# A change to a kernel

A Trainium2 kernel in Tile. Each change is traced through the code before it is run; then its result is given, and at the end why.

## The inputs

From the reference program:

~~~python
D_MODEL = 2048
BATCH = 1
SEQ = 256
DEPTH = 1
N_HEADS_A = 16
D_LAT = 256
D_HEAD_A = 128
D_ATTN = N_HEADS_A * D_HEAD_A
N_HEADS_IDX = 16
D_IDX = 64
TOPK_MAX = 256
Q_BLOCK = 128
D_RNN = 2048
N_BLK_RNN = 16
D_BLK_RNN = D_RNN // N_BLK_RNN
CONV_W = 4
LRU_C = 8.0
N_BUCKETS = 32
MAX_DIST = 128
ALPHA = (2 * DEPTH) ** 0.25
BETA = (8 * DEPTH) ** -0.25
LN_EPS = 1e-5
IN_SIZES = (N_HEADS_A * D_LAT, D_LAT, D_ATTN, N_HEADS_IDX * D_IDX, D_IDX, N_HEADS_IDX,
            D_RNN, D_RNN, D_MODEL, D_MODEL)
D_IN = sum(IN_SIZES)
SPLIT_POINTS = tuple(int(v) for v in np.cumsum(IN_SIZES)[:-1])
kernel_name = "hybrid_dsa_rglru_gated_deepnorm"
_drawn_inputs = setup_inputs
def setup_inputs(seed: int = 0) -> dict:
    key = jax.random.key(seed)
    ks = jax.random.split(key, 18)
    f32 = jnp.float32
    nrm = lambda k, shape, s: jax.random.normal(k, shape, f32) * s
    u = jax.random.uniform(ks[9], (DEPTH, D_RNN), f32, 0.9, 0.999)
    p = u ** (1.0 / LRU_C)
    lru_lambda = jnp.log(p) - jnp.log1p(-p)
    return {
        "x": jax.random.normal(ks[0], (BATCH, SEQ, D_MODEL), f32),
        "w_in": nrm(ks[1], (DEPTH, D_MODEL, D_IN), D_MODEL ** -0.5),
        "kv_norm_g": 1.0 + nrm(ks[2], (DEPTH, D_LAT), 0.02),
        "w_uv": nrm(ks[3], (DEPTH, N_HEADS_A, D_LAT, D_HEAD_A), D_LAT ** -0.5),
        "w_branch_a": nrm(ks[4], (DEPTH, D_ATTN, D_MODEL), BETA * D_ATTN ** -0.5),
        "conv_w": nrm(ks[5], (DEPTH, CONV_W, D_RNN), CONV_W ** -0.5),
        "conv_b": nrm(ks[6], (DEPTH, D_RNN), 0.02),
        "w_gate_a": nrm(ks[7], (DEPTH, N_BLK_RNN, D_BLK_RNN, D_BLK_RNN), D_BLK_RNN ** -0.5),
        "b_gate_a": nrm(ks[8], (DEPTH, D_RNN), 0.02),
        "w_gate_x": nrm(ks[10], (DEPTH, N_BLK_RNN, D_BLK_RNN, D_BLK_RNN), D_BLK_RNN ** -0.5),
        "b_gate_x": nrm(ks[11], (DEPTH, D_RNN), 0.02),
        "lru_lambda": lru_lambda,
        "w_branch_b": nrm(ks[12], (DEPTH, D_RNN, D_MODEL), BETA * D_RNN ** -0.5),
        "rel_bias": nrm(ks[13], (N_BUCKETS, N_HEADS_A), 0.5),
        "w_out": nrm(ks[14], (DEPTH, D_MODEL, D_MODEL), BETA * D_MODEL ** -0.5),
        "ln_g": 1.0 + nrm(ks[15], (DEPTH, D_MODEL), 0.02),
        "ln_b": nrm(ks[16], (DEPTH, D_MODEL), 0.02),
    }
def setup_inputs(seed=0):
    import zlib
    import numpy as np
    out = dict(_drawn_inputs(seed))
    spreads = {}
    factors = {'kv_norm_g': 8.0,
     'conv_b': 59.504,
     'w_gate_a': 32.112,
     'b_gate_a': 64.0,
     'b_gate_x': 64.0,
     'lru_lambda': 29.464,
     'rel_bias': 6.067,
     'ln_g': 7.535,
     'ln_b': 7.967,
     'w_gate_x': 8.0}
    for name, (base, spread) in spreads.items():
        noise = np.random.default_rng([zlib.crc32(name.encode()), seed]).standard_normal(out[name].shape)
        drawn = base * np.exp(spread * noise) if base else spread * noise
        out[name] = __import__('jax').numpy.asarray(drawn.astype(out[name].dtype))
    for name, factor in factors.items():
        out[name] = (out[name] * factor).astype(out[name].dtype)
    return out
~~~

## The kernel

This version passes the check below. Parts that the changes do not touch are left out, as marked.

~~~python
import math
from contextlib import ExitStack
import numpy as np
import concourse.bass as bass
import concourse.tile as tile
from concourse import mybir
from concourse._compat import with_exitstack
from concourse.masks import make_identity
F32 = mybir.dt.float32
F32R = mybir.dt.float32r
AF = mybir.ActivationFunctionType
OP = mybir.AluOpType
PSUM = bass.MemoryType.PSUM
DRAM = bass.MemoryType.DRAM
P = 128
T = 256
DM = 2048
KT = DM // P
# ... lines 19 to 38 left out
A_Q = A_K + DI
NA = A_Q + 4 * P
VL = 512
HG = 4
SLAB = HG * VL
CHUNKS = ("ga", "ba", "gb", "bb")
def col_jobs():
    jobs = [("qi", i) for i in range(4, 8)]
    jobs += [("ag", i) for i in range(16)]
    jobs += [("q", i) for i in range(2 * NH)]
# ... lines 49 to 69 stand in the diff
    return steps[:1] if i == 3 else steps[i - 4:i - 3] if i > 4 else []
def ticks(job):
    return 16 if job[0] in CHUNKS else 4
class Rows:
    def __init__(self, parts):
        self.parts = parts
    def __getitem__(self, key):
        p, k, c = key
        if isinstance(k, slice):
            e = k.start // (KT // 2)
            return self.parts[e][p, k.start - e * (KT // 2):k.stop - e * (KT // 2), c]
        return self.parts[k // (KT // 2)][p, k % (KT // 2), c]
@with_exitstack
def layer(ctx, tc, ar, out):
    nc = tc.nc
    jobs = col_jobs()
    at, end = {}, 0
# ... lines 87 to 92 stand in the diff
    wpool = ctx.enter_context(pool("wpool"))
    big = ctx.enter_context(pool("big"))
    ev = ctx.enter_context(pool("ev"))
    psum = ctx.enter_context(tc.tile_pool(name="psum", bufs=1, space=PSUM))
    dram = ctx.enter_context(tc.tile_pool(name="dram", bufs=1, space=DRAM))
    ctx.enter_context(tc.manual_schedule())
    def f(ap):
        return ap.bitcast(F32)
    def hi_of(hi, src):
        nc.scalar.activation(hi, src, AF.Copy)
    def lo_of(lo, src, hi):
        nc.vector.tensor_sub(lo, src, f(hi))
    accs, auxs = [0, 1, 2, 3], [4, 5, 6, 7]
    def bank(n, name):
        return psum.tile([P, 512], F32, name=name, tag=f"bank{n}", bufs=1)
    def acc_tile(name):
        accs.append(accs.pop(0))
        return bank(accs[-1], name)
    def aux_tile(name):
        auxs.append(auxs.pop(0))
        return bank(auxs[-1], name)
# ... lines 114 to 121 left out
    def spawn(t, gen):
        agenda.setdefault(t, []).append(gen)
    def tick(t):
        for gen in agenda.pop(t, []):
            try:
                wait = next(gen)
            except StopIteration:
                continue
            spawn(t + (wait or 1), gen)
    zero = const.tile([P, P], mybir.dt.bfloat16, name="zero")
    nc.vector.memset(zero, 0.0)
    one = const.tile([P, 1], F32, name="one")
    nc.vector.memset(one, 1.0)
    nc.scalar.activation(one, one, AF.Copy)
    eps = const.tile([P, 1], F32, name="eps")
    nc.vector.memset(eps, EPS)
    ident = const.tile([P, P], F32, name="ident")
    make_identity(nc, ident)
    params = const.tile([P, 8, 16], F32, name="params")
    causal = const.tile([P, 2, T], F32, name="causal", tag="causal", bufs=1)
    mask = const.tile([P, 2, T], F32, name="mask")
    kvg = const.tile([P, DL], F32, name="kvg")
    relb = const.tile([P, P], F32, name="relb")
    c8 = const.tile([P, 16], F32, name="c8")
    nc8 = const.tile([P, 16], F32, name="nc8")
    xs = Rows([big.tile([P, KT // 2, 2 * T], F32R, name=f"xs{e}", tag=f"xs{e}", bufs=1) for e in range(2)])
    dv = dram.tile([NH, VL], F32, name="dv")
    dz = [dram.tile([P, HG, VL], F32, name=f"dz{g}") for g in range(NH // HG)]
    tiles = [job for job in jobs if job[0] not in CHUNKS]
    halves, where = [], {}
    for job in jobs:
        if job[0] == "q" and job[1] % 8 == 4:
            where["uv", job[1] // 8] = len(halves)
            halves.append(("wuv", job[1] // 8, 0))
        for pc in range(8 if job[0] in CHUNKS else 2):
            step = seven(job) and (seven(job)[0], seven(job)[1][pc])
            if step and step[1] is not None:
                where[step] = len(halves)
                halves += [(step[0] + e, step[1], 0) for e in "ab"]
            where[job, pc] = len(halves)
            halves.append(("w" + job[0], job[1], pc) if job[0] in CHUNKS else ("wt", tiles.index(job), pc))
        if job[0] == "q":
# ... lines 164 to 172 stand in the diff
    st = {"load": 0, "split": 0}
    def load_to(n):
        while st["load"] < min(n, len(halves)):
            i = st["load"]
            kind, a, s = halves[i]
            st["load"] += 1
            if kind in ("s1b", "s2b", "t1b") or kind in ("j2", "j4") and a % 2:
                continue
            if kind == "s1a":
                nc.sync.dma_start(form[a], ar["wgb"][0, 4 + a // 2, :, a % 2, :])
            if kind == "t1a":
                if a == 0:
                    t2.append(big.tile([P, KT // 2, 2 * T], F32, name="t2", tag="xs0", bufs=1))
                nc.sync.dma_start(t2[0][:, a, :], ar["wbb"][1, 4 + a // 2, :, a % 2, :])
            raw = wpool.tile([P, 1024], F32, name=f"raw{i}", tag="raw", bufs=4)
            raws[i] = raw
            if kind == "t2":
                nc.sync.dma_start(raw[:, :512], ar["wbb"][0, 4 + a // 2, :, a % 2, :])
                continue
            if kind == "wt":
                src = ar["wt"][a, :, s * 8:(s + 1) * 8, :].rearrange("p k c -> p (k c)")
            elif kind == "j1":
                src = ar["wj"][a].rearrange("p k c -> p (k c)")
            elif kind in ("j2", "j3", "j4"):
                src = {"j2": ar["wgb"][3, 4 + a // 2], "j3": ar["wga"][2, a], "j4": ar["wga"][2, 4 + a // 2]}[kind]
                src = src.rearrange("p k c -> p (k c)")
            elif kind in ("s1a", "s2a"):
                src = ar["ws"][a + (8 if kind == "s2a" else 0)].rearrange("p k c -> p (k c)")
            elif kind == "t1a":
                src = ar["wbp"][a].rearrange("p k c -> p (k c)")
            elif kind == "t3":
                src = ar["wbb"][1, 4 + a].rearrange("p k c -> p (k c)")
            else:
                src = ar[kind][a, s].rearrange("p k c -> p (k c)")
            nc.sync.dma_start(raw, src)
    form = {}
    t2 = []
    def sums(i):
        kind, k, _ = halves[i]
        if kind in ("j2", "j4") and k % 2:
            i = next(n for n in reversed(range(i)) if halves[n][:2] == (kind, k - 1))
# ... lines 214 to 226 left out
        if kind == "t2":
            return nc.vector.tensor_sub(raw[:, 512:], t2[0][:, k, :], raw[:, :512])
        nc.vector.tensor_sub(raw[:, 512:], raw[:, 512:], raw[:, :512])
        if kind == "t1a":
            return nc.vector.tensor_sub(t2[0][:, k, :], t2[0][:, k, :], raw[:, 512:])
        nc.vector.tensor_sub(form[k], form[k], raw[:, 512:])
    def split_to(n):
        while st["split"] < min(n, len(halves)):
            i = st["split"]
            kind, k, _ = halves[i]
            follower = halves[i + 1][0] if i + 1 < len(halves) else None
            if follower in ("s1a", "t1a"):
                load_to(i + 2)
                sums(i + 1)
            load_to(i + 1)
            if NZ <= i < NZ + 4:
                raw = raws.pop(i)
                pieces = []
                for e in range(2):
                    late = i == NZ + 3 and e == 1
                    hi, lo = slot(f"wh{i}_{e}", late=late), slot(f"wl{i}_{e}", late=late)
# ... lines 248 to 250 left out
                    pieces.append((hi, lo))
                parts[i] = pieces
            else:
                if kind in ("s1b", "t1b"):
                    raw = raws.pop(i - 1)
                    v2 = form[k] if kind == "s1b" else t2[0][:, k, :]
                    nc.vector.tensor_sub(raw[:, 512:], v2, raw[:, :512])
                    src = [(slice(0, 512), v2), (slice(512, 1024), raw[:, 512:])]
                elif kind == "j1":
                    src = [(slice(0, 512), raws.pop(i)[:, :512]), (slice(512, 1024), form[k])]
                elif kind in ("j2", "j4"):
                    n = i if k % 2 == 0 else next(n for n in reversed(range(i)) if halves[n][:2] == (kind, k - 1))
                    raw = raws.pop(n) if k % 2 else raws[n]
# ... lines 264 to 266 left out
                else:
                    raw = raws[i] if kind in ("s1a", "t1a") else raws.pop(i)
# ... lines 269 to 277 left out
                parts[i] = (hi, lo)
            if follower in ("j1", "j2", "j3", "j4", "t2"):
                load_to(i + 2)
                sums(i + 1)
            st["split"] += 1
# ... lines 283 to 285 left out
    def mm6(o, pairs):
        n = len(pairs)
        for i, ((sh, sl), (mh, ml)) in enumerate(pairs):
# ... lines 289 to 298 left out
    with pool("pha", side="right") as pha:
# ... lines 300 to 311 left out
        def split_a(k):
            xr, wr = ins[k]
            hi_of(xs[:, k, :T], xr)
            lo_of(xs[:, k, T:], xr, xs[:, k, :T])
# ... lines 316 to 387 left out
    def post_a():
# ... lines 389 to 391 left out
        tmp = idx.tile([P, 3, 2], F32, name="rt")
# ... lines 393 to 438 left out
    def scores(i):
# ... lines 440 to 447 left out
        for g in range(2):
            rl.append(idx.tile([P, 2 * T], F32, name=f"rl{i}_{g}", tag="rl", bufs=4))
# ... lines 450 to 515 left out
    def values(g):
        i = where["uv", g]
        split_to(i + 5)
        load_to(i + 9)
        hi, lo = parts.pop(i)
# ... lines 521 to 524 left out
        split_to(i + 6)
        load_to(i + 10)
        def post():
            hi = att.tile([P, 2, 4 * P], F32R, name=f"vh{g}", tag="vh", bufs=2)
            lo = att.tile([P, 2, 4 * P], F32R, name=f"vl{g}", tag="vl", bufs=2)
            for s in range(2):
                hi_of(hi[:, s, :], pss[s])
            yield
            for s in range(2):
                lo_of(lo[:, s, :], pss[s], hi[:, s, :])
            vs[g] = (hi, lo)
        return post()
    qs = {}
    def post_q(i, ps):
        h, d = divmod(i, 2)
        s = yield from evac(ps, f"q{i}")
# ... lines 541 to 546 left out
    us = {}
    def head(h):
        q = qs.pop(h)
# ... lines 550 to 556 left out
        bm = bias.pop(h)
# ... lines 558 to 601 left out
        s = yield from evac(ps, f"pv{h}")
        yield
        u = tmp_tile(f"ua{h}", "u", 2)
        nc.vector.tensor_mul(u, s, gates.pop(("ag", h))[:, h % 2 * T:(h % 2 + 1) * T])
        yield
        us[h] = slot(f"ua{h}", late=h > 13)
        hi_of(us[h][:, :T], u)
        yield
        lo_of(us[h][:, T:], u, us[h][:, :T])
    gates = {}
    def post_ag(i, ps):
# ... lines 613 to 615 left out
        s = yield from evac(ps, f"ag{i}")
# ... lines 617 to 620 left out
    def post_ga(i, pss):
        for t in range(2):
            g = gates["ga", i, t] = gate_tile(f"ga{i}_{t}")
            nc.scalar.activation(g, pss[t], AF.Sigmoid)
            yield
    def post_gb(i, pss):
        for t in range(2):
            g = gates["gb", i, t] = gate_tile(f"gb{i}_{t}", "form")
# ... lines 629 to 635 left out
    def gate_bb(i):
        for t in range(2):
            g = gates["gb", i, t]
            nc.scalar.activation(g, g, AF.Sigmoid)
            yield 2
    def merge(i, t, product):
        g = gates["gb", i, t]
        nc.vector.tensor_mul(g, g, product)
        nc.vector.tensor_add(g, g, gates.pop(("ga", i, t)))
    def turn(i, banks):
        gs = [gates.pop(("gb", i, t)) for t in range(2)]
        for e in range(2):
            ps = bank(banks[e], f"psm{i}_{e}").rearrange("p (d s) -> p d s", d=2)
            for d in range(2):
                for t in range(2):
                    c = slice((2 * e + d) * P, (2 * e + d + 1) * P)
                    nc.tensor.transpose(ps[:, d, t * P:(t + 1) * P], gs[t][:, c], ident)
            yield
            d = slice(4 * i + 2 * e, 4 * i + 2 * e + 2)
# ... lines 655 to 666 stand in the diff
        m, e, z, q = (t[:, i, :] for i in range(4))
        nc.vector.tensor_scalar(m, lam, -1.0, None, op0=OP.mult)
        yield
        nc.vector.tensor_tensor(e, m, lam, op=OP.min)
        yield
        nc.scalar.activation(e, e, AF.Exp)
        yield
        nc.vector.tensor_scalar(z, e, 2.0, None, op0=OP.add)
        yield
        nc.vector.reciprocal(z, z)
# ... lines 677 to 706 left out
    def post_xr(n, ps):
        xp = rp.tile([P, T + 3], F32, name=f"xp{n}", tag="xp", bufs=2)
        nc.gpsimd.memset(xp[:, 0:3], 0.0)
        yield from evac(ps, f"xr{n}", dst=xp[:, 3:])
# ... lines 711 to 754 left out
    def post_rg(n, ps):
        s = yield from evac(ps, f"rg{n}")
# ... lines 757 to 769 left out
        us[n] = slot(f"ub{n}", late=n > 13)
        hi_of(us[n][:, :T], u)
        yield
        lo_of(us[n][:, T:], u, us[n][:, :T])
# ... lines 774 to 777 left out
    def load_norm():
        for e, k in enumerate(("lng", "lnb")):
            nc.gpsimd.dma_start(gb[e], ar[k].to_broadcast([P, DM]))
            yield 10
    S = {}
    def load_quarters(n):
        x = [gate_tile(f"form{n}_{j}", "form") for j in range(8)]
        form.update(enumerate(x))
# ... lines 786 to 790 left out
    def four(x, j):
        first, second = (x[e].rearrange("p (k t) -> p k t", k=2) for e in (j, j + 4))
        return [v[:, :, c] for v in (first, second) for c in (slice(0, P), slice(P, T))]
    def rows2(t):
        return t.rearrange("p (k t) -> p k t", k=2)
    def quarter_sums():
        x = yield from load_quarters(1)
# ... lines 798 to 801 left out
        for j in range(4):
# ... lines 803 to 805 left out
            v = [rows2(tmp_tile(f"sum{j}_{i}", tag, bufs))
                 for i, (tag, bufs) in enumerate((("g", 2), ("g", 2), ("u", 2), ("r", 3)))]
# ... lines 808 to 819 left out
    SJ = {}
    def early_sums():
        x = yield from load_quarters(0)
        yield 8
        homes = {(s, j): slot(f"sj{s}_{j}").rearrange("p (k e t) -> p k e t", k=2, e=2)
                 for s, j in [(1, j) for j in range(4)] + [(s, j) for j in range(4) for s in (2, 4)]}
        for j in range(4):
            yield 2
            a11, a21, a12, a22 = four(x, j)
            v = {s: rows2(tmp_tile(f"sumj{j}_{s}", tag, 2)) for s, tag in ((1, "g"), (2, "g"), (4, "u"))}
# ... lines 830 to 840 left out
    def late_sum(j):
        d = rows2(tmp_tile(f"s3d_{j}", "s"))
        x = [f(xs[:, 2 * j:2 * j + 2, c:c + P]) for c in (0, P, T, T + P)]
# ... lines 844 to 847 left out
        if j % 2:
            spare = const.tile([P, 2, T], F32R, name=f"spare{j}", tag="causal", bufs=1)
            hi, lo = (spare[:, i, :] for i in range(2))
        else:
            hi, lo = (ev.tile([P, T], F32R, name=f"s3{i}_{j}", tag="g", bufs=2) for i in "hl")
# ... lines 853 to 860 left out
    def quarter_step(job, k):
        i = where[job, k]
        split_to(i + 5)
        load_to(i + 9)
        def a(row, t):
            return xs[:, row, t * P:(t + 1) * P], xs[:, row, T + t * P:T + (t + 1) * P]
        todo = {"j1": lambda: ((1, a(k, 0)), (5, SJ[1, k])),
                "j2": lambda: ((3, SJ[4, k]), (6, SJ[2, k])),
                "j3": lambda: ((7, SJ[3, 2 * k]), (7, SJ[3, 2 * k + 1])),
                "j4": lambda: ((2, a(8 + k, 0)), (4, a(8 + k, 1)))}[job]()
        if k == 0:
            for p in sorted({p for p, _ in todo}):
                psj[p] = bank(3 if p in (1, 2, 3) else 7, f"psj_{p}")
        for e, (p, (mh, ml)) in enumerate(todo):
            hi, lo = (v[:, e * 512:(e + 1) * 512] for v in parts[i])
            last = k == (3 if job == "j3" else 7) and (p != 7 or e == 1)
# ... lines 877 to 879 left out
        parts.pop(i)
        split_to(i + 6)
        load_to(i + 10)
# ... lines 883 to 887 left out
    def after_j2():
# ... lines 889 to 893 left out
        gates["gb", 3, 0] = gate_tile("gb3_0")
        nc.vector.tensor_add(gates["gb", 3, 0], psj[3], cq["c"])
    def after_j3():
        nc.vector.tensor_add(cq["b"], psj[7], cq["b"])
        yield
        gates["gb", 3, 1] = gate_tile("gb3_1")
        nc.vector.tensor_add(gates["gb", 3, 1], psj[7], cq["c"])
    def after_j4():
# ... lines 902 to 904 left out
        accs.insert(0, 3)
        auxs.append(7)
# ... lines 907 to 910 left out
    after = {"j1": after_j1, "j2": after_j2, "j3": after_j3, "j4": after_j4}
    ps7 = {}
    def seven_step(phase, k):
        i = where[phase, k]
        split_to(i + 5)
        load_to(i + 9)
        def a(row, t):
            return xs[:, row, t * P:(t + 1) * P], xs[:, row, T + t * P:T + (t + 1) * P]
        todo = {"s1": ((1, a(k, 0), i, 0), (5, S[1, k], i, 1), (6, S[2, k], i + 1, 0), (7, S[3, k], i + 1, 1)),
                "s2": ((2, a(8 + k, 0), i, 0), (3, S[4, k], i, 1), (4, a(8 + k, 1), i + 1, 0))}[phase]
        if k == 0:
            for p, *_ in todo:
                ps7[p] = aux_tile(f"ps7_{p}")
        for p, (mh, ml), n, e in todo:
            hi, lo = (v[:, e * 512:(e + 1) * 512] for v in parts[n])
            nc.tensor.matmul(ps7[p], mh, hi, start=k == 0, stop=False)
            nc.tensor.matmul(ps7[p], mh, lo, start=False, stop=False)
            nc.tensor.matmul(ps7[p], ml, hi, start=False, stop=k == 7)
            if e == 1:
                split_to(i + 6)
                load_to(i + 10)
        for n in (i, i + 1):
            parts.pop(n)
        split_to(i + 7)
        load_to(i + 11)
# ... lines 936 to 945 left out
    def after_s2():
# ... lines 947 to 949 left out
        for t in range(2):
            gates["gb", 0, t] = gate_tile(f"gb0_{t}", "form")
        yield
        nc.vector.tensor_add(gates["gb", 0, 0], ps7[3], u4)
        nc.scalar.activation(gates["gb", 0, 1], c22, AF.Copy)
        for t, v in enumerate((u1, u3)):
            g = gates["ga", 3, t] = gate_tile(f"ga3_{t}", "form")
            nc.scalar.activation(g, v, AF.Sigmoid)
    SB = {}
    psb = {}
    def branch_sums(g):
        a, b = slice(4 * g, 4 * g + 4), slice(8 + 4 * g, 12 + 4 * g)
        if g == 0:
            SB.update((i, sp.tile([P, 2, 8, P], F32R, name=f"sb{i}", tag="s", bufs=4)) for i in range(1, 5))
# ... lines 964 to 967 left out
        nc.vector.tensor_sub(x[2], x[1], x[2])
        nc.vector.tensor_sub(x[4], x[4], x[2])
        yield
        for i in SB:
            hi_of(SB[i][:, 0, a, :], x[i])
        yield 2
        for i in SB:
            lo_of(SB[i][:, 1, a, :], x[i], SB[i][:, 0, a, :])
            if i == 2:
# ... lines 977 to 989 stand in the diff
                    psb[p] = bank(n, f"psb_{p}")
        elif phase == "t2":
            todo = ((2, a(8 + k, 0), i, 0), (4, a(8 + k, 1), i, 1))
            if k == 0:
# ... lines 994 to 1000 stand in the diff
            first = k == 0 and (phase != "t3" or e == 0)
            last = k == (3 if phase == "t3" else 7) and (phase != "t3" or e == 1)
            nc.tensor.matmul(psb[p], mh, hi, start=first, stop=False)
            nc.tensor.matmul(psb[p], mh, lo, start=False, stop=False)
            nc.tensor.matmul(psb[p], ml, hi, start=False, stop=last)
            if phase == "t1" and n == 2:
                parts.pop(i + 1)
                split_to(i + 6)
                load_to(i + 10)
        parts.pop(i)
        if phase == "t1":
            split_to(i + 7)
            load_to(i + 11)
    def after_t1():
        nonlocal gb
        u = sp.tile([P, 4, 512], F32, name="ubranch", tag="s", bufs=4)
        gb = [sp.tile([P, DM], F32, name=f"gb{e}", tag="s", bufs=4) for e in range(2)]
        psb["u"] = [u[:, i, :] for i in range(4)]
        u1, u3, u4, c22 = psb["u"]
        nc.scalar.activation(u1, psb[1], AF.Copy)
        nc.vector.tensor_add(u4, psb[6], u1)
        nc.vector.tensor_add(u3, psb[7], u4)
        nc.vector.tensor_add(c22, psb[5], u3)
        nc.vector.tensor_add(u4, psb[5], u4)
        yield
        yield from load_norm()
    def after_t2():
        u1, u3, u4, c22 = psb["u"]
        xs.parts[0] = big.tile([P, KT // 2, 2 * T], F32R, name="m0", tag="xs0", bufs=1)
        nc.vector.tensor_add(u1, psb[2], u1)
        merge(0, 0, u1)
        nc.vector.tensor_sub(u3, u3, psb[4])
        yield
        merge(0, 1, u3)
# ... lines 1035 to 1049 stand in the diff
        spawn(D0 + t, late_sum(j))
    spawn(at["ga", 0] + 2, quarter_sums())
    spawn(0, post_a())
    for i in range(4):
        spawn(1 + i, post_qi(i, psq[i]))
    spawn(25, rel())
    spawn(D0 + 118, lru_consts())
    for i in range(8):
        spawn(12 + 8 * (i // 2) + 2 * (i % 2), scores(i))
    spawn(13 + 4 * 7 + 6, top_keys())
    for h in range(NH):
        spawn(D0 + 8 * h + 9, load_bias(h))
        spawn(D0 + 8 * h + 18, head(h))
    for q in range(4):
        spawn(C0 + 4 if q == 0 else C0 + 16 * q - 3, load_wg(q))
    for n in range(16):
        spawn(G0 + 14 + 4 * n // 3, decay(n))
# ... lines 1067 to 1075 stand in the diff
        hi, lo = w[i] if isinstance(w, list) else (p[:, i * 512:(i + 1) * 512] for p in w)
        mh = xd[:, t * P:(t + 1) * P]
        ml = xd[:, T + t * P:T + (t + 1) * P]
        nc.tensor.matmul(o, mh, hi, start=d == first, stop=False)
        nc.tensor.matmul(o, mh, lo, start=False, stop=False)
        nc.tensor.matmul(o, ml, hi, start=False, stop=d == final)
    def seams(t):
        nonlocal att_stack, att, rnn_stack, rp, dec_stack, v, fin, y, sp
        if t == D0:
            idx_stack.close()
            att_stack = ExitStack()
            att = att_stack.enter_context(pool("att", side="right"))
        if t == C0:
            att_stack.close()
            rnn_stack = ExitStack()
            rp = rnn_stack.enter_context(pool("rnn", side="right"))
        if t == G0 + 14:
            rnn_stack.close()
            sp = ctx.enter_context(pool("spool", side="right"))
            dec_stack = ExitStack()
            v = dec_stack.enter_context(pool("dec", side="right")).tile([P, 16, T], F32, name="decay")
        if t == FIN:
            dec_stack.close()
            fin = ctx.enter_context(pool("fin", side="right"))
            y = [fin.tile([P, DM], F32, name=f"y{e}") for e in range(2)]
            spawn(t, load_rows())
    att_stack = att = rnn_stack = rp = dec_stack = v = fin = y = gb = sp = None
    def chunk(kind, i):
        rhs = us if kind in ("ba", "bb") else {k: xs[:, k, :] for k in range(KT)}
        pss = [acc_tile(f"ps_{kind}{i}_{t}") for t in range(2)]
        phase, steps = seven((kind, i)) or (None, (None,) * 8)
        for qt in range(16):
# ... lines 1108 to 1120 stand in the diff
            if qt % 2:
                parts.pop(n)
            tick(t)
            if qt % 2 == 0:
                split_to(n + 5)
                load_to(n + 9)
        spawn(t + 1, posts[kind](i, pss))
    def pair(kind, i):
        t0 = at[kind, i]
        pss = [acc_tile(f"ps_{kind}{i + e}") for e in range(2)]
        for qt in range(8):
            t = t0 + qt
            seams(t)
            high, e, half = qt < 4, qt // 2 % 2, qt % 2
            n0 = where[(kind, i), 0]
            n = n0 + 2 * e + half
            w = parts[n][0 if high else 1]
            for kk in range(8):
                mm(pss[e], w[:, kk * P:(kk + 1) * P], xs[:, half * 8 + kk, :], high, high and half + kk == 0,
                   not high and half == 1 and kk == 7)
            if not high:
                parts.pop(n)
            tick(t)
            split_to(n + 5 if not high else n0 + 5)
            load_to(n + 9 if not high else n0 + 9)
            if not high and half:
                spawn(t + 1, posts[kind](i + e, pss[e]))
    def single(i):
        t0 = at["q", i]
        if i % 8 == 4:
            spawn(t0, values(i // 8))
        if i == 0:
            accs.remove(3)
            auxs.remove(7)
        ps = acc_tile(f"ps_q{i}")
        for qt, high in enumerate((True, False, False, True)):
            t, half = t0 + qt, qt // 2
            seams(t)
            n = where[("q", i), half]
            w = parts[n][0 if high else 1]
            for kk in range(8):
                mm(ps, w[:, kk * P:(kk + 1) * P], xs[:, half * 8 + kk, :], high, qt + kk == 0, qt == 3 and kk == 7)
            if qt % 2:
                parts.pop(n)
            tick(t)
            split_to(n + (6 if qt % 2 else 5))
            load_to(n + (10 if qt % 2 else 9))
        spawn(t0 + 4, post_q(i, ps))
        for job, k in quarters(i):
            quarter_step(job, k)
            if k == (3 if job == "j3" else 7):
                spawn(t0 + 4, after[job]())
    for kind, i in jobs:
        if kind in CHUNKS:
            chunk(kind, i)
        elif kind == "q":
# ... lines 1177 to 1185 stand in the diff
            nc.vector.scalar_tensor_tensor(to, y[t][:, c], ALPHA, ps, op0=OP.mult, op1=OP.add)
        nc.vector.bn_stats(st6[t][:, e, :], to)
        rows.append((t, c, to))
    eye = const.tile([P, P], F32R, name="eye")
    mcol = const.tile([P, P], F32R, name="mcol")
    mrow = const.tile([P, P], F32R, name="mrow")
    minus = const.tile([P, 2], F32, name="minus")
    ay, yg, ng = [], [], []
    def scaled_rows():
        ay.extend(gt.tile([P, 512], F32R, name=f"ay{e}", tag="gate", bufs=8) for e in range(2))
        ng.extend(gt.tile([P, 512], F32R, name=f"ng{ec}", tag="form", bufs=8) for ec in range(3))
# ... lines 1197 to 1203 left out
        for ec in range(3):
            yield 2
            g = gb[0][:, ec * 512:(ec + 1) * 512]
            hi_of(ng[ec], g)
            yield
            q = slice(32, 64)
            lo_of(ng[ec][q], g[q], ng[ec][q])
    def out_post(ec, pss):
        c = slice(ec * 512, (ec + 1) * 512)
        for t in range(2):
            residual(t, c, ec, pss[t])
            yield
        v = y[1][:, c]
        yg.append([gt.tile([P, 512], F32R, name=f"yg{ec}_{e}", tag="gate", bufs=8) for e in range(2)])
        nc.vector.tensor_mul(v, v, gb[0][:, c])
        yield
        hi_of(yg[ec][0], v)
        yield
        lo_of(yg[ec][1], v, yg[ec][0])
    rows = []
    def normalise(t):
        mean = mv[t][:, 0:1]
        nc.vector.bn_aggr(mv[t], st6[t])
        mine, theirs = [], []
        for c, v in [(c, v) for u, c, v in rows if u == t]:
            if c.start == 512:
                theirs.append((slice(512, 768), v[:, :256]))
                mine.append((slice(768, 1024), v[:, 256:]))
            else:
                (theirs if c.start == 1024 else mine).append((c, v))
        theirs.sort(key=lambda r: -r[0].start)
        def centre(c, v):
            nc.vector.scalar_tensor_tensor(v, v, mean, gb[0][:, c], op0=OP.subtract, op1=OP.mult)
        def finish(c, v):
            nc.vector.scalar_tensor_tensor(y[t][:, c], v, r, gb[1][:, c], op0=OP.mult, op1=OP.add)
            nc.sync.dma_start(out[t * P:(t + 1) * P, c], y[t][:, c])
        root = rsqrt(mv[t][:, 1:2], [tmp[t][:, i:i + 1] for i in range(3)], 1.0)
        next(root)
        nc.vector.tensor_scalar(tmp[t][:, 3:4], mean, -1.0, None, op0=OP.mult)
        for c, v in theirs:
            nc.scalar.activation(y[t][:, c], v, AF.Identity, bias=tmp[t][:, 3:4])
            nc.gpsimd.tensor_mul(y[t][:, c], y[t][:, c], gb[0][:, c])
# ... lines 1246 to 1251 left out
        for c, v in theirs:
            nc.scalar.activation(y[t][:, c], y[t][:, c], AF.Identity, scale=r)
            nc.gpsimd.tensor_add(y[t][:, c], y[t][:, c], gb[1][:, c])
# ... lines 1255 to 1260 left out
    def normalise_last():
        t = 1
        mean = mv[t][:, 0:1]
        psz = rows[-1][2]
        cs = [slice(ec * 512, (ec + 1) * 512) for ec in range(4)]
        order = (2, 1, 0)
        ps = {ec: bank(n, f"psn{ec}") for ec, n in zip(order, (5, 6, accs[3]))}
        for ec in order:
            for e in range(2):
                nc.tensor.matmul(ps[ec], eye, yg[ec][e], start=e == 0, stop=False)
        nc.vector.bn_aggr(mv[t], st6[t])
        root = rsqrt(mv[t][:, 1:2], [tmp[t][:, i:i + 1] for i in range(3)], 1.0)
# ... lines 1273 to 1277 left out
        pm = bank(accs[2], "pm")
        nc.tensor.matmul(pm[:, :P], mcol, eye, start=True, stop=True)
        hi_of(mrow, pm[:, :P])
        for ec in order:
            nc.tensor.matmul(ps[ec], mrow, ng[ec], start=False, stop=True)
        next(root)
        try:
            next(root)
        except StopIteration as e:
            r = e.value
        theirs = [(cs[2], ps[2])]
        for c, v in theirs:
            nc.scalar.activation(y[t][:, c], v, AF.Identity, scale=r)
            nc.gpsimd.tensor_add(y[t][:, c], y[t][:, c], gb[1][:, c])
        for c, v in theirs:
            nc.scalar.dma_start(out[t * P:(t + 1) * P, c], y[t][:, c])
        nc.vector.scalar_tensor_tensor(psz, psz, mean, gb[0][:, cs[3]], op0=OP.subtract, op1=OP.mult)
# ... lines 1295 to 1338 stand in the diff
            for e in range(2):
                nc.tensor.matmul(ps, eye, ay[e], start=e == 0, stop=False)
        for n in range(NZ, NZ + 8):
            for i in range(2):
                d = 2 * (n - NZ) + i
                products(ps, parts[n], i, d, xs[:, d, :], t, first=-1 if t else 0)
            tick(t0)
            t0 += 1
            split_to(len(halves))
        residual(t, slice(3 * 512, 4 * 512), 3, ps, done=t == 1)
# ... lines 1349 to 1353 left out
def t5_bucket(dist):
# ... lines 1355 to 1357 left out
    return np.where(n < 16, n, np.minimum(large, 31))
def lay_out(x, w_in, kv_norm_g, w_uv, w_branch_a, conv_w, conv_b, w_gate_a, b_gate_a,
# ... lines 1360 to 1362 left out
    ar["xT"] = x[0].T.reshape(KT, P, T)
    ar["xres"] = x[0]
    ar["wA"] = np.concatenate([w[:, O_C:O_C + DL], w[:, O_WI:O_WI + NI], w[:, O_KI:O_KI + DI],
                               w[:, O_QI:O_QI + 4 * P]], axis=1).reshape(KT, P, NA)
    src = {"qi": O_QI, "ag": O_AG, "q": O_Q, "xr": O_XR, "rg": O_RG}
    tiles = [job for job in col_jobs() if job[0] not in CHUNKS]
    wt = np.empty((len(tiles), P, KT, P), np.float32)
    for j, (kind, i) in enumerate(tiles):
        o = src[kind] + i * P
        wt[j] = w[:, o:o + P].reshape(KT, P, P).transpose(1, 0, 2)
    ar["wt"] = wt
    for kind, m in (("ga", w[:, O_GA:O_GA + DM]), ("gb", w[:, O_GB:O_GB + DM]),
                    ("ba", w_branch_a[0]), ("bb", w_branch_b[0]), ("o", w_out[0])):
        ar["w" + kind] = m.reshape(8, 2, P, 4, 512).transpose(3, 0, 2, 1, 4)
    ar["ws"] = np.stack([w[:, O_GA + 3 * 512:O_GA + 4 * 512].reshape(KT, P, 512),
                         w[:, O_GB:O_GB + 512].reshape(KT, P, 512)], axis=2)
    wb = w_branch_b[0, :DM // 2].reshape(KT // 2, P, 4, 512)
    ar["wbp"] = wb[:, :, :2]
    ar["wj"] = np.stack([w[:DM // 2, O_GA + 2 * 512:O_GA + 3 * 512].reshape(KT // 2, P, 512),
                         w[:DM // 2, O_GB + 3 * 512:O_GB + 4 * 512].reshape(KT // 2, P, 512)], axis=2)
# ... lines 1383 to 1389 left out
    ar["causal"] = np.where(t[None, :] <= t[:, None], np.float32(0), np.float32(NEG)).reshape(2, P, T).transpose(1, 0, 2)
    ar["onehot"] = (np.arange(P)[:, None] == t5_bucket(T - 1 - np.arange(VL))[None, :]).astype(np.float32)
    return {k: np.ascontiguousarray(v) for k, v in ar.items()}
def kernel(**inputs):
    import concourse.bacc as _bacc
    from concourse.bass_utils import run_bass_kernel_spmd as _run
    arrays = lay_out(**{k: np.asarray(v) for k, v in inputs.items()})
    nc = _bacc.Bacc("TRN2", target_bir_lowering=False, num_devices=1,
                    dynamic_dma_scratch_size=4096)
    aps = {k: nc.dram_tensor(f"in_{k}", a.shape, mybir.dt.from_np(a.dtype), kind="ExternalInput").ap()
           for k, a in arrays.items()}
# ... lines 1401 to 1403 left out
    r = _run(nc, [{f"in_{k}": a for k, a in arrays.items()}], core_ids=[0])
    return r.results[0]["out_0"].reshape(1, T, DM)
~~~

## The check

Each version is built for the chip and then run in the instruction-level simulator with its race detector on. The run must end, and the outputs must be finite and agree with the reference within bounds. A version can fail by a data race, a semaphore race, a deadlock, NaN or inf, wrong values, a read of memory that it has not written, or a refusal by the build. The simulator fills memory that was never written with NaN and refuses most reads of bytes that still belong to an earlier tile. Tile gives a tile its slot at its first write; tiles of one tag take their slots in the order in which the code first writes them, while other ready work may be reordered; a deadlock over slots is found when the kernel is built.

## Change 1, to the kernel above

~~~diff
--- before.py
+++ after.py
@@ -49,21 +49,25 @@
     jobs += [("ga", i) for i in range(2)] + [("ba", i) for i in range(4)]
     jobs += [("xr", i) for i in range(16)]
     jobs += [("gb", i) for i in range(1, 3)] + [("rg", i) for i in range(16)]
-    jobs += [("bb", i) for i in (2, 3)]
     return jobs
 def seven(job):
     return {("ba", 1): ("s1", (0, None, 1, None, 2, None, 3, None)),
             ("ba", 2): ("s1", (4, None, 5, None, 6, None, 7, None)),
-            ("ba", 3): ("s2", tuple(range(8))),
-            ("bb", 3): ("t1", tuple(range(8)))}.get(job)
+            ("ba", 3): ("s2", tuple(range(8)))}.get(job)
+TICKS = {"bb": 2, "o": 2, "t1": 2, "t2": 1, "t3": 1}
+LAST = (("t1", 7), ("t2", 7), ("t3", 3))
+TURN = {2: 5, 3: 3}
 def tail_order():
-    order = []
-    for pc in range(4, 8):
-        order += [("o", 0, pc), ("t2", 2 * pc - 8), ("t2", 2 * pc - 7)]
-    for pc in range(4, 8):
-        order += [("o", 1, pc), ("t3", pc - 4)]
-    order += [("o", ec, 2 * e + pc) for e in range(2) for ec in range(2) for pc in range(2)]
-    return order + [("o", 2, pc) for pc in range(8)]
+    order = [("bb", 2, pc) for pc in range(8)]
+    for pc in range(8):
+        order += [("t1", pc // 2)] if pc % 2 == 0 else []
+        order += [("bb", 3, pc)]
+    order += [("o", 0, 4), ("t1", 4), ("o", 0, 5), ("t1", 5), ("o", 1, 4), ("t1", 6), ("o", 1, 5), ("t1", 7)]
+    order += [("o", 0, 6), ("t2", 0), ("o", 1, 6), ("t2", 1), ("o", 0, 7), ("t2", 2), ("o", 1, 7), ("t2", 3)]
+    order += [("o", 2, 4), ("t2", 4), ("t2", 5), ("o", 2, 5), ("t2", 6), ("t2", 7)]
+    order += [("o", 2, 6), ("t3", 0), ("t3", 1), ("o", 2, 7), ("t3", 2), ("t3", 3)]
+    order += [("o", ec, pc) for pc in range(2) for ec in range(3)]
+    return order + [("o", ec, pc) for ec in range(3) for pc in (2, 3)]
 def quarters(i):
     steps = [("j1", k) for k in range(8)] + [("j2", k) for k in range(8)]
     steps += [("j3", k) for k in range(4)] + [("j4", k) for k in range(8)]
@@ -87,6 +91,10 @@
     for job in jobs:
         at[job] = end
         end += ticks(job)
+    B0 = end
+    for item in tail_order():
+        at[item] = end
+        end += TICKS[item[0]]
     def pool(name, side=None, **kw):
         return tc.tile_pool(name=name, bufs=1, side=side, **kw)
     const = ctx.enter_context(pool("const"))
@@ -164,9 +172,12 @@
             for step in quarters(job[1]):
                 where[step] = len(halves)
                 halves.append((*step, 0))
-    for job in tail_order():
-        where[job] = len(halves)
-        halves.append(("wo", *job[1:]) if job[0] == "o" else (*job, 0))
+    for item in tail_order():
+        where[item] = len(halves)
+        if item[0] == "t1":
+            halves += [(item[0] + e, item[1], 0) for e in "ab"]
+        else:
+            halves.append(("w" + item[0], *item[1:]) if item[0] in ("o", "bb") else (*item, 0))
     NZ = len(halves)
     halves += [("wo", 3, pc) for pc in range(8)]
     raws, parts = {}, {}
@@ -655,12 +666,11 @@
             hi_of(xs[:, d, :T], ps)
             lo_of(xs[:, d, T:], ps, xs[:, d, :T])
     def post_bb(i, pss):
-        banks = accs[:2] if i == 2 else accs[2:]
         for t in range(2):
             merge(i, t, pss[t])
             yield
-        yield 2 if i == 3 else 5
-        yield from turn(i, banks)
+        yield TURN[i]
+        yield from turn(i, (0, 1) if i == 2 else (2, 3))
     def lru_consts():
         lam = params[:, 7, :]
         t = const.tile([P, 4, 16], F32, name="lru")
@@ -977,13 +987,13 @@
                 yield
     def branch_step(phase, k):
         i = where[phase, k]
+        split_to(i + 5)
+        load_to(i + 9)
         def a(row, t):
             return us[row][:, t * P:(t + 1) * P], us[row][:, T + t * P:T + (t + 1) * P]
         def s(n, k):
             return SB[n][:, 0, k, :], SB[n][:, 1, k, :]
         if phase == "t1":
-            split_to(i + 5)
-            load_to(i + 9)
             todo = ((1, a(k, 0), i, 0), (6, s(2, k), i + 1, 0), (7, s(3, k), i + 1, 1), (5, s(1, k), i, 1))
             if k == 0:
                 for p, n in ((1, 4), (6, 5), (7, 6), (5, 7)):
@@ -994,7 +1004,7 @@
                 psb[2], psb[4] = bank(4, "psb_2"), bank(5, "psb_4")
         else:
             if k == 0:
-                psb[3] = bank(7, "psb_3")
+                psb[3] = bank(4, "psb_3")
             todo = tuple((3, s(4, 2 * k + e), i, e) for e in range(2))
         for n, (p, (mh, ml), m, e) in enumerate(todo):
             hi, lo = (w[:, e * 512:(e + 1) * 512] for w in parts[m])
@@ -1035,15 +1045,15 @@
         yield
         merge(1, 1, c22)
         yield
-        yield from turn(0, (5, 6))
+        yield from turn(0, (5, 5))
     def after_t3():
         u1, u3, u4, c22 = psb["u"]
         nc.vector.tensor_add(u4, psb[3], u4)
         merge(1, 0, u4)
         yield
-        yield from turn(1, (5, 6))
+        yield from turn(1, (5, 4))
     posts = {"qi": post_qi, "ag": post_ag, "q": post_q, "ga": post_ga, "ba": post_ba, "xr": post_xr,
-             "rg": post_rg, "gb": post_gb, "bb": post_bb}
+             "rg": post_rg, "gb": post_gb}
     D0, C0, G0 = at["q", 0], at["xr", 0], at["gb", 1]
     spawn(D0 - 30, early_sums())
     for j, t in enumerate((76, 79, 83, 87)):
@@ -1067,9 +1077,8 @@
     for q in range(4):
         spawn(G0 + 37 + q // 2, roots(q))
     for i in range(4):
-        spawn(at["bb", max(i, 2)] + (4, 8, 4, 4)[i] + (0 if i > 1 else 2), gate_bb(i))
-    B0 = at["bb", 2]
-    FIN = B0 + 15
+        spawn(B0 + (16, 20, 4, 24)[i], gate_bb(i))
+    FIN = B0 + 16
     spawn(B0 - 5, branch_sums(0))
     spawn(B0 + 8, branch_sums(1))
     def products(o, w, i, d, xd, t, first=0, final=KT - 1):
@@ -1108,13 +1117,8 @@
             t, n = at[kind, i] + qt, where[(kind, i), qt // 2]
             seams(t)
             if qt % 2 == 0 and steps[qt // 2] is not None:
-                if phase == "t1":
-                    branch_step(phase, steps[qt // 2])
-                    if steps[qt // 2] == 7:
-                        spawn(t, after_t1())
-                else:
-                    seven_step(phase, steps[qt // 2])
-                if steps[qt // 2] == 7 and phase != "t1":
+                seven_step(phase, steps[qt // 2])
+                if steps[qt // 2] == 7:
                     spawn(t, after_s1() if phase == "s1" else after_s2())
             for e in range(2):
                 products(pss[e], parts[n], qt % 2, qt, rhs[qt], e)
@@ -1177,9 +1181,9 @@
             single(i)
         elif i % 2 == 0:
             pair(kind, i)
-    st6 = [fin.tile([P, 4, 6], F32, name=f"st{t}") for t in range(2)]
-    mv = [fin.tile([P, 2], F32, name=f"mv{t}") for t in range(2)]
-    tmp = [fin.tile([P, 4], F32, name=f"lt{t}") for t in range(2)]
+    st6 = [const.tile([P, 4, 6], F32, name=f"st{t}") for t in range(2)]
+    mv = [const.tile([P, 2], F32, name=f"mv{t}") for t in range(2)]
+    tmp = [const.tile([P, 4], F32, name=f"lt{t}") for t in range(2)]
     def residual(t, c, e, ps, done=False):
         to = ps if done else y[t][:, c]
         if not done:
@@ -1295,44 +1299,50 @@
         for c, v in [(cs[3], psz), (cs[1], ps[1]), (cs[0], ps[0])]:
             nc.vector.scalar_tensor_tensor(y[t][:, c], v, r, gb[1][:, c], op0=OP.mult, op1=OP.add)
             nc.sync.dma_start(out[t * P:(t + 1) * P, c], y[t][:, c])
-    t0 = end
-    pso = {(ec, t): bank(accs[2 * ec + t], f"pso{ec}_{t}") for ec in range(1) for t in range(2)}
-    first = {0: 8, 1: 8, 2: 0}
-    final = {0: 7, 1: 7, 2: KT - 1}
-    count = {}
-    for job in tail_order():
-        n = where[job]
+    accs[:] = range(4)
+    auxs[:] = range(4, 8)
+    banks = {("bb", 2): (0, 1), ("bb", 3): (2, 3), ("o", 0): (0, 1), ("o", 1): (2, 3), ("o", 2): (6, 7)}
+    order = tail_order()
+    todo = {}
+    for item in order:
+        if item[0] in ("bb", "o"):
+            todo.setdefault(item[:2], []).append(2 * item[2])
+    rows_of = {k: (v[0], v[-1] + 1) for k, v in todo.items()}
+    sums_of = {}
+    first_o2 = NZ - 8
+    for item in order:
+        n, t0 = where[item], at[item]
         ahead = max(0, n - NZ + 9) // 2
-        if job[0] == "o":
-            _, ec, pc = job
-            if job == ("o", 2, 0):
+        if item[0] in ("bb", "o"):
+            key, pc = item[:2], item[2]
+            if key not in sums_of:
+                sums_of[key] = [bank(b, f"ps_{key[0]}{key[1]}_{t}") for t, b in enumerate(banks[key])]
+            if n == NZ - 8:
                 spawn(t0, scaled_rows())
-            if (ec, 0) not in pso:
-                b = accs[2:] if ec == 1 else (4, 7)
-                pso.update(((ec, t), bank(b[t], f"pso{ec}_{t}")) for t in range(2))
             for i in range(2):
                 d = 2 * pc + i
                 for t in range(2):
-                    products(pso[ec, t], parts[n], i, d, xs[:, d, :], t, first[ec], final[ec])
-                tick(t0)
-                t0 += 1
+                    products(sums_of[key][t], parts[n], i, d, us[d] if key[0] == "bb" else xs[:, d, :], t, *rows_of[key])
+                seams(t0 + i)
+                tick(t0 + i)
                 if i == 0:
                     split_to(n + 5 + ahead)
                     load_to(n + 9 + ahead)
             parts.pop(n)
-            count[ec] = count.get(ec, 0) + 1
-            if count[ec] == 8:
-                spawn(t0, out_post(ec, [pso[ec, t] for t in range(2)]))
+            todo[key].pop(0)
+            if not todo[key]:
+                post = post_bb if key[0] == "bb" else out_post
+                spawn(t0 + 2, post(key[1], sums_of[key]))
         else:
-            branch_step(*job)
-            tick(t0)
-            t0 += 1
+            branch_step(*item)
+            for i in range(TICKS[item[0]]):
+                seams(t0 + i)
+                tick(t0 + i)
             split_to(n + 6)
             load_to(n + 10)
-            if job == ("t2", 7):
-                spawn(t0, after_t2())
-            if job == ("t3", 3):
-                spawn(t0, after_t3())
+            if item in LAST:
+                spawn(t0 + TICKS[item[0]], {"t1": after_t1, "t2": after_t2, "t3": after_t3}[item[0]]())
+    t0 = end
     for t in range(2):
         ps = bank(accs[t], f"psz{t}")
         if t:
~~~

### Trace

1. Hunks, in order.
- `col_jobs`, `seven`: "bb" leaves the jobs and t1 leaves chunk bb3. `TICKS`, `LAST`, `TURN` and a new `tail_order` appear.
- `at` gets tail items, with `B0 = end`.
- `where`/`halves`: t1 adds two entries (t1a, t1b), bb gives kind "wbb".
- `post_bb`: turn banks are fixed at (0,1) and (2,3).
- `branch_step`: `split_to`/`load_to` now run for every phase; psb[3] moves from bank 7 to bank 4.
- `after_t2`/`after_t3`: turn banks (5,5) and (5,4).
- `gate_bb` spawn times change; FIN becomes B0+16.
- `chunk`: the t1 branch goes.
- st/mv/lt move from pool fin to const.
- Main tail loop: banks bb2 (0,1), bb3 (2,3), o0 (0,1), o1 (2,3), o2 (6,7).

2. Tick table relative to B0, from `TICKS`. bb2 0–15; t1 0 at 16; bb3 pc0 18, pc1 20; t1 1 22; bb3 24, 26; t1 2 28; bb3 30, 32; t1 3 34; bb3 36, 38. Then o0.4 40, t1 4 42, o0.5 44, t1 5 46, o1.4 48, t1 6 50, o1.5 52, t1 7 54, o0.6 56, t2 0 58, o1.6 59, t2 1 61, o0.7 62, t2 2 64, o1.7 65, t2 3 67, o2.4 68, t2 4/5 70/71, o2.5 72, t2 6/7 74/75, o2.6 76, t3 0/1 78/79, o2.7 80, t3 2/3 82/83. Then o.0 at 84/86/88, o.1 at 90/92/94, o0.2 96, o0.3 98, o1.2 100, o1.3 102, o2.2 104, o2.3 106; end 108. Each item calls `tick` for every one of its ticks, so no spawned generator is skipped, and FIN=16 is reached by `seams(t0 + i)` in t1 0.

3. Do the `o` products read xs rows before they are written? post_bb(2) starts at 14+2=16: merges at 16 and 17, `yield TURN[i]` at 18, turn at 23. Rows 8,9 are written at 24 and 10,11 at 25; o0.4 is at 40. post_bb(3) starts at 40: merges 40, 41, turn at 45, rows 12,13 at 46 and 14,15 at 47; o0.6 is at 56. after_t2 starts at 76, its turn at 79, rows 0,1 at 80 and 2,3 at 81; o0.0 is at 84. after_t3 starts at 84, its turn at 85, rows 4,5 at 86 and 6,7 at 87; o0.2 is at 96. All precede their readers.

4. Start and stop flags. For o0 the `todo` list is [8,10,12,14,0,2,4,6], so `rows_of` is (8, 7); bb gives (0, 15). The start matmul is at d=8 and the stop at d=7, both reached once. The Trainium skill's PSUM page says a first matmul clears the bits of its whole bank, so no other group may open in banks 0–3 between. o0 holds banks 0,1 from 40 to 98, after turn(2) ended at 25. o1 holds 2,3 from 48, after turn(3) ended at 47. o2 holds 6,7 from 68. Turns 0 and 1 use only 4 and 5. No group is cut.

5. Bank hand-overs in 4–7. t1 uses 4,5,6,7. after_t1 is spawned at 54+2=56 and reads psb[1], [6], [7], [5] before its first `yield`; t2 opens 4,5 at 58 and o2 opens 6,7 at 68. after_t2 at 76 reads psb[2] and psb[4] before its first `yield`; `psb[3] = bank(4, ...)` is first written at 78. turn(0) writes bank 5 at 79 and again at 80, but the e=0 `hi_of`/`lo_of` come before the e=1 transposes. turn(1) takes 5 at 85 and 4 at 86; psb[3] was read at 84. These close.

6. Does bb2's fixed pair 0,1 collide with the last rg pair? Previously `acc_tile` rotated. Now rg15's post is spawned at t+1 = B0 and is emitted after the first bb2 products. Counting 32 singles and ga0 over three banks, then the insert of 3, rg14 lands in 3 and rg15 in one of 0, 1, 2, depending on calls in left-out lines. If it is bank 1, is there a cycle? The new tile's matmul waits on TensorE for ps_rg15's release. The evacuation needs only rg15's finished matmuls and sits behind earlier work of another engine, none of which consumes a bb2 product (first reader: merge at 16). TensorE stalls, then continues. The exact body of `evac` is left out, but no cycle is printed.

7. Closing banks. `accs[:] = range(4)` gives psz banks 0 and 1, pm bank 2, psn banks 5, 6 and 3. out_post(0) runs from 98+2=100 and reads banks 0,1 at 100 and 101; psz0 starts at 108. out_post(1) reads 2,3 at 104 and 105; out_post(2) reads 6,7 at 108 and 109. yg is appended at 102, 106, 110, in ec order. Good.

8. Halves, raws and slots. t1a 0 stays at index B+8 (B being bb2's first half), so the `t2` tile takes tag xs0 no earlier than before: the last rg `load_to` reaches B+8 exclusively. Every t1 precedes every t2, so `sums` for t2 reads final t2[0][:, k]. m0 is created at 76, after t2 7 at 75. With `split_to(i + 5)` the live parts are i..i+4, five, as in an `o` item. In t1, pop(i+1) then split_to(i+6) leaves five; pop(i) then split_to(i+7) leaves five. At most four raws are loaded ahead, a t1b sharing its t1a's raw.

9. Tags "gate", "form" and "s". scaled_rows starts when n is NZ-8, which is o1.1 at 92; there are 16 ticks left plus 16 in the psz loop. By then merges 0–3 and turns 0–3 (the last at 87) have given back the gates, so two ay, three ng and six yg fit in eight slots per tag. In "s", after_t1 needs three tiles; SB1–3 end with t1 7, and SB4 stays for t3. That makes four.

10. Gate order. gate_bb starts at 16, 20, 4 and 24 for i = 0..3; the first merges of those gates are at 76, 78, 16 and 40. Sigmoid comes first each time. branch_sums keeps its starts; t1 0 stays at 16 and later k only move later. FIN moves later by one tick, which gives `decay` readers more room.

11. Names and space. st/mv/lt must leave fin because fin is still None when those lines now run; const holds them, 240 bytes per partition before padding. That growth is small and the total cannot be formed. y and gb are read inside functions after 16 and 57. `first_o2` is unused; `posts["bb"]` has no remaining reader in `chunk`.

12. Forecast: no fault follows from the printed lines. The riskiest new access is bb2's first write to banks 0 and 1 beside ps_rg15; it closes because its evacuation depends on nothing issued after that write. Next is the single bank 5 in turn(0), closed by reads placed before the second transposes. What remains open is const's space and the unseen rotation. A pass is expected.

Verdict before the run: it passes the check (chance of passing: 77 in 100).

### Result

The version passed the check.

## Why change 1 passed

A near version read memory that it had not written, or went out of bounds:

~~~text
RuntimeError: Attempt to read data for sbuf tensor m0_9853 (id: 1737) accessed memory that's potentially conflicting with
  - t2_8914 (line 196, id: 1578)
~~~

From that version to this one:

~~~diff
--- before.py
+++ after.py
@@ -64,7 +64,7 @@
         order += [("bb", 3, pc)]
     order += [("o", 0, 4), ("t1", 4), ("o", 0, 5), ("t1", 5), ("o", 1, 4), ("t1", 6), ("o", 1, 5), ("t1", 7)]
-    for i, o in enumerate([(0, 6), (1, 6), (0, 7), (1, 7), (2, 4), (2, 5), (2, 6), (2, 7)]):
-        order += [("o", *o), ("t2", i)]
-    order += [("t3", i) for i in range(4)]
+    order += [("o", 0, 6), ("t2", 0), ("o", 1, 6), ("t2", 1), ("o", 0, 7), ("t2", 2), ("o", 1, 7), ("t2", 3)]
+    order += [("o", 2, 4), ("t2", 4), ("t2", 5), ("o", 2, 5), ("t2", 6), ("t2", 7)]
+    order += [("o", 2, 6), ("t3", 0), ("t3", 1), ("o", 2, 7), ("t3", 2), ("t3", 3)]
     order += [("o", ec, pc) for pc in range(2) for ec in range(3)]
     return order + [("o", ec, pc) for ec in range(3) for pc in (2, 3)]
~~~

Rows 0 to 7 of `xs` are most exposed: `after_t2` replaces `xs.parts[0]` with `m0`, tag `xs0`, whose bytes were `t2`'s. The rule comes from code and check: a tile gets its slot at its first write, so a read emitted earlier finds `t2`'s bytes. In the tail loop, `products` precedes `tick(t0 + i)`, so row 0 must be written in an earlier tick.

Counted from `B0`, `("t2", 7)` runs at 75 and `after_t2` at 76. Three yields put the first transposes of `turn(0, (5, 5))` at 79, `hi_of(xs[:, d, :T], ps)` for rows 0 and 1 at 80, and rows 2 and 3 at 81. `("o", 0, 0)` reads row 0 at 84. The line that keeps this is `("o", 2, 4), ("t2", 4), ("t2", 5), ...`, which puts t2 7 early and o2.6, o2.7 after it.

In the near version each t2 follows one o item, so t2 7 runs at 79 and the t3 items at 80 to 83. `after_t2` starts at 80, transposes at 83 and writes row 0 in tick 84, after that tick's products have read it. The message names `m0_9853` against `t2_8914` but no instruction; the o0.0 read is likely.

On a chip. No chip run of this version is shown, and a pass in the simulator leaves that open.

The trace in hindsight. The forecast was right. Step 3 decided it: "rows 0,1 at 80 and 2,3 at 81; o0.0 is at 84" recounts correctly, a margin of four ticks that the near version uses up. The step does not mention that products are emitted before the tick, which makes equal ticks fail. Step 12 ranks bb2's banks beside ps_rg15 as riskiest; the near run points to `m0` instead. Step 6 rested on left-out `evac` and on the starting bank rotation, step 11 on a space total that could not be formed; the pass settles both for the build and simulator.

To carry over. When a tail's order is changed and a generator replaces a tile under a name that a later matmul reads, count ticks from the generator's spawn to its first write, and require that tick to be strictly before the reader's when the reader is emitted before the tick.
